# A change to a kernel

A Trainium2 kernel in raw Bass. Each change is traced through the code before it is run; then its result is given, and at the end why.

## The inputs

From the reference program:

~~~python
D_MODEL = 1024
BATCH = 1
SEQ = 512
DEPTH = 4
DEC_BATCH = 8
DEC_SEQ = 8
PAST_LEN = 1024
PAGE_SIZE = 128
N_MIXERS = 3
N_GMLP_LAYERS = (DEPTH + 2) // 3
N_CONV_LAYERS = (DEPTH + 1) // 3
N_MLA_LAYERS = DEPTH // 3
ALPHA = (2.0 * DEPTH) ** 0.25
BETA = (8.0 * DEPTH) ** -0.25
LN_EPS = 1e-5
RMS_EPS = 1e-6
GMLP_DIM = 2 * D_MODEL
GMLP_GROUPS = 8
GMLP_CHUNK = 128
CONV_WIDTH = 31
MLA_HEADS = 8
MLA_Q_RANK = 384
MLA_KV_RANK = 256
MLA_NOPE = 128
MLA_ROPE = 64
MLA_V = 128
ROPE_THETA = 10000.0
Q_BLOCK = 128
MLA_SCALE = (MLA_NOPE + MLA_ROPE) ** -0.5
FFN_DIM = ((8 * D_MODEL + 3 * 256 - 1) // (3 * 256)) * 256
kernel_name = 'hybrid_gmlp_conformer_mla_adaln_deepnorm_step'
~~~

The reference program's inputs, by name, type and shape:

~~~text
x_prompt: float32 [1, 512, 1024]
x_sample: float32 [8, 8, 1024]
cache_ckv: float32 [1, 80, 128, 256]
cache_krope: float32 [1, 80, 128, 64]
state_conv: float32 [1, 8, 30, 1024]
page_table: int32 [8, 8]
c_prompt: float32 [1, 1024]
c_sample: float32 [8, 1024]
ada_w: float32 [4, 1024, 6144]
ada_b: float32 [4, 6144]
ln_mix_g: float32 [4, 1024]
ln_mix_b: float32 [4, 1024]
ln_ffn_g: float32 [4, 1024]
ln_ffn_b: float32 [4, 1024]
ffn_w_gate: float32 [4, 1024, 2816]
ffn_w_up: float32 [4, 1024, 2816]
ffn_w_down: float32 [4, 2816, 1024]
gmlp_w_in: float32 [2, 1024, 4096]
gmlp_ln_g: float32 [2, 2048]
gmlp_ln_b: float32 [2, 2048]
gmlp_w_s: float32 [2, 8, 128, 128]
gmlp_b_s: float32 [2, 8, 128]
gmlp_w_out: float32 [2, 2048, 1024]
conv_w_pw1: float32 [1, 1024, 2048]
conv_b_pw1: float32 [1, 2048]
conv_w_dw: float32 [1, 31, 1024]
conv_b_dw: float32 [1, 1024]
conv_ln_g: float32 [1, 1024]
conv_ln_b: float32 [1, 1024]
conv_w_pw2: float32 [1, 1024, 1024]
conv_b_pw2: float32 [1, 1024]
mla_w_down: float32 [1, 1024, 704]
mla_g_q: float32 [1, 384]
mla_g_kv: float32 [1, 256]
mla_w_uq: float32 [1, 384, 1536]
mla_w_uk: float32 [1, 256, 8, 128]
mla_w_uv: float32 [1, 256, 8, 128]
mla_w_o: float32 [1, 1024, 1024]
~~~

## The kernel

This version passes the check below. Parts that the changes do not touch are left out, as marked.

~~~python
from contextlib import ExitStack
import numpy as np
import concourse.bass as bass
from concourse import mybir
F32 = mybir.dt.float32
F32R = mybir.dt.float32r
I32 = mybir.dt.int32
ACT = mybir.ActivationFunctionType
ALU = mybir.AluOpType
AX = mybir.AxisListType
P = 128
D = 1024
KT = D // P
SEQ = 512
DEC_B, DEC_T = 8, 8
NS = DEC_B * DEC_T
TOK = SEQ + NS
HALF = TOK // 2
HP = SEQ - HALF
TT = 5
DEPTH = 4
NC = 1 + DEC_B
ADA_M = 6 * KT
FFN = 2816
GDIM = 2048
GROUPS = 8
# ... lines 27 to 39 left out
UNIT = 1024
SLOTS, BANKS = 5, 4
# ... lines 42 to 50 left out
RING_T = 4
# ... lines 52 to 57 left out
    def up(self, k=1):
        self.n += k
        return self.n
# ... lines 61 to 64 left out
def half_cols(h):
    return slice(h * HALF, (h + 1) * HALF)
def trunk(nc, A, O):
    ctx = ExitStack()
    with ctx:
        def sem(name):
            return ctx.enter_context(nc.semaphore(name))
        top = [-(-nc.sbuf_base // 64) * 64]
        def at(name, shape, dt, offset):
            return nc.alloc_sbuf_tensor_at(name, shape, dt, offset=offset)
        def size(shape):
            n = 4
            for s in shape[1:]:
                n *= s
            return -(-n // 64) * 64
        def sb(name, shape, dt=F32):
            t = at(name, shape, dt, top[0])
            top[0] += size(shape)
            return t
        def region(nbytes):
            start = top[0]
            top[0] += nbytes
            return start
        class Place:
            def __init__(self, start, nbytes, tag):
                self.at, self.end, self.tag = start, start + nbytes, tag
            def __call__(self, name, shape, dt=F32):
                t = at(name, shape, dt, self.at)
                self.at += size(shape)
                assert self.at <= self.end, (self.tag, name, self.at - self.end)
                return t
        ident = sb("ident", [P, P])
        ones = sb("ones", [P, P])
        xa = sb("xa", [P, KT, TOK])
        par = sb("par", [P, C_END])
        cs = sb("cs", [P, RING_T, KT, NC])
        cb = sb("cb", [P, RING_T, KT, NC])
        ag = sb("ag", [P, 2 * DEPTH + 1, KT])
        ab = sb("ab", [P, 2 * DEPTH + 1, KT])
# ... lines 104 to 112 stand in the diff
        w_lo = sb("w_lo", [P, SLOTS, UNIT], F32R)
        w_raw = at("w_raw", [P, SLOTS, UNIT], F32, top[0] - size([P, SLOTS, UNIT]))
        HB = 2 * KT * TOK * 4
        h_at = region(HB)
        h_hi = at("h_hi", [P, KT, TOK], F32R, h_at)
        h_lo = at("h_lo", [P, KT, TOK], F32R, h_at + HB // 2)
        a_at = region(HB)
        a_hi = at("a_hi", [P, KT, TOK], F32R, a_at)
        a_lo = at("a_lo", [P, KT, TOK], F32R, a_at + HB // 2)
        LNB = 4 * TOK * 8
# ... lines 123 to 136 left out
        SB = nc.sbuf_usable_end - s_at
        HFB = 2 * 4 * HALF * 4
        hf_at = s_at + (SB - HFB) // 64 * 64
        hf = at("hf", [P, 2, 4, HALF], F32, hf_at)
        sp0 = Place(s_at, SB, "setup")
        x_in = sp0("x_in", [P, TT, D])
        stage = sp0("stage", [P, 4, P])
        sp1 = Place(s_at, SB, "gmlp")
        v_sb = sp1("v_sb", [P, TT, GDIM])
        wsT = sp1("wsT", [P, GROUPS, P])
# ... lines 147 to 155 stand in the diff
        ws_raw = ga("ws_raw", [P, GROUPS, P])
        wss_raw = ga("wss_raw", [NS, GROUPS, P])
        tril = ga("tril", [P, P])
        ada_w0 = ga("ada_w0", [P, ADA0, 2048])
        bst = ga("bst", [P, TT, GROUPS, 6])
        sp2 = Place(s_at, SB, "conv")
        full = sp2("full", [P, 2, FULL])
        yc = sp2("yc", [P, KT, TOK])
        stT = sp2("stT", [P, KT, DEC_B * CTX])
        snew = sp2("snew", [P, 2, NS])
# ... lines 166 to 224 left out
        pb = ctx.enter_context(nc.psum_tensor("pb", [P, 8, 512], F32))
# ... lines 226 to 234 left out
        acc_ready = sem("acc_ready")
        acc_free = sem("acc_free")
        aux_ready = sem("aux_ready")
        aux_free = sem("aux_free")
# ... lines 239 to 248 left out
        a_ready = sem("a_ready")
# ... lines 250 to 255 left out
        yc_ready = sem("yc_ready")
        var_ready = sem("var_ready")
        std_ready = sem("std_ready")
        sg_ready = sem("sg_ready")
        v_ready = sem("v_ready")
        ws_in = sem("ws_in")
# ... lines 262 to 267 stand in the diff
        full_ready = sem("full_ready")
        wd_ready = sem("wd_ready")
        diag_free = sem("diag_free")
        diag_ready = sem("diag_ready")
        st_ready = sem("st_ready")
        d_ready = sem("d_ready")
# ... lines 274 to 294 left out
        def one(t, m, cols=slice(None)):
            return t[:, m, cols]
        def per_row(t, e, m):
            r = t[:, e % RING_T, m, :]
            return r[:, 0:1], r[:, 1:NC].unsqueeze(2).to_broadcast([P, DEC_B, DEC_T])
        def bt(ap):
            return ap.rearrange("p (b t) -> p b t", b=DEC_B)
# ... lines 302 to 322 left out
        plan = Plan()
# ... lines 324 to 327 left out
        def plan_down_norm(w, k0, kt, by_half=False):
# ... lines 329 to 434 left out
        def _(sp):
# ... lines 436 to 445 left out
            for name in ("conv_b_pw1", "conv_b_dw", "conv_ln_g", "conv_ln_b", "conv_b_pw2", "c_prompt", "c_sample"):
                src = A[name].rearrange("l (m c) -> (l m) c", c=P)
# ... lines 448 to 451 left out
            for dst, src in loads:
                sp.dma_start(dst, src).then_inc(const_in, 16)
            U = Tally()
            def load_to(end):
                while U.n < end:
                    u = U.n
                    s = u % SLOTS
                    if u >= SLOTS:
                        sp.wait_ge(acc_ready, plan.freed[u - SLOTS])
                    at_ = 0
                    for src in plan.srcs[u]:
                        words = src.shape[1] * src.shape[2]
                        sp.dma_start(w_raw[:, s, at_:at_ + words].rearrange("p (k n) -> p k n", k=src.shape[1]), src
                                     ).then_inc(raw_full[s], 16)
                        at_ += words
                    U.up()
# ... lines 468 to 478 left out
            def ffn(l):
# ... lines 480 to 491 left out
                load_to(plan.mark[l, "end"])
            ada_to(0, KT)
            a_n = Tally()
            for l in range(DEPTH):
                j, t = l // 3, 2 * l
                if l % 3 == 0:
                    for gg in range(GROUPS):
                        load_to(plan.mark[l, "v", gg])
                        if l == 0:
                            ada_to(0, KT + sum(ADA_V[:gg]) + ADA0)
# ... lines 502 to 508 stand in the diff
                                             .partition_broadcast(P)).then_inc(gb_full[g % 2], 16)
                            sp.dma_start(bsb[:, g % 2, :], A["gmlp_b_s"][j, g:g + 1, :]
                                         .broadcast_to([P, P])).then_inc(gb_full[g % 2], 16)
                            a_n.up(4)
                elif l % 3 == 1:
                    a_n.up(16)
                else:
                    load_to(plan.mark[l, "q"])
# ... lines 517 to 535 left out
                    sp.wait_ge(nm_ready, 4 * HEADS + DEC_B // 2)
# ... lines 537 to 549 left out
            for n in range(2):
                sp.wait_ge(vo_done[n], VOUTS * 16 + 16)
            sp.wait_ge(kv_out, 64)
        @block.gpsimd
        def _(pool):
# ... lines 555 to 565 left out
            U = Tally()
# ... lines 567 to 607 left out
        def _(pe):
            pe.sem_inc(diag_free, 2)
            U, G, X, AR, PR, AT, AB = [Tally() for _ in range(7)]
            def take_units(k):
                pe.wait_ge(split_full, U.n + k)
                slots = [(U.n + n) % SLOTS for n in range(k)]
                U.up(k)
                return slots
            def mm(out, lhsT, rhs, start, stop):
                return nc.tensor.matmul(out, lhsT, rhs, start=start, stop=stop)
# ... lines 618 to 639 left out
            def acc_bank():
                pe.wait_ge(acc_free, G.n + 1)
                return G.n % BANKS
            def aux_bank():
                pe.wait_ge(aux_free, X.n + 1)
                return BANKS + X.n % BANKS
            def product(out, ks, w_at, m_hi, m_lo, w_moves=False):
                n = len(ks)
                for q, k in enumerate(ks):
                    s, cols = w_at(k)
# ... lines 650 to 655 left out
            def half_product(slot, kt, h, act, waits=None, a_waits=None):
                b = acc_bank()
                hi, lo = act
                if waits is not None or a_waits is not None:
                    for k in range(kt):
                        if k % 4 == 0 and a_waits is None:
                            pe.wait_ge(h_ready, 4 * waits + 2 * h + k // 4 + 1)
                        elif k % 4 == 0:
                            pe.wait_ge(a_ready, 8 + a_waits + 8 * h + k + 4)
                        for e, (w, a) in enumerate(((w_hi, hi), (w_hi, lo), (w_lo, hi))):
                            last = mm(pb[:, b, 0:HALF], w[:, slot, k * P:(k + 1) * P], a[:, k, half_cols(h)],
                                      k == 0 and e == 0, k == kt - 1 and e == 2)
                else:
                    last = product(pb[:, b, 0:HALF], range(kt), lambda k: (slot, slice(k * P, (k + 1) * P)),
                                   lambda k: hi[:, k, half_cols(h)], lambda k: lo[:, k, half_cols(h)])
                last.then_inc(acc_ready, 1)
                G.up()
            def transposes(parts):
                b = aux_bank()
                for n, (c0, src) in enumerate(parts):
                    rows, cols = src.shape
# ... lines 677 to 686 stand in the diff
            def two_banks(t, h):
                banks = []
                for _ in range(2):
                    banks.append(aux_bank())
                    X.up()
                stat_banks[t, h] = banks
                return [pb[:, b, 0:HALF] for b in banks]
            def second_stats():
                mean_p, sq_p = two_banks(NT.n, 1)
                cols = half_cols(1)
# ... lines 697 to 700 left out
                mm(mean_p, ones[:], part[:, 0, 1, cols], False, True).then_inc(mean_ready, 1)
                mm(sq_p, ones[:], part[:, 1, 1, cols], False, True).then_inc(aux_ready, 1)
# ... lines 703 to 706 left out
            def first_four(t, h, step, units=None):
                for part_ in range(2):
                    pe.wait_ge(h_ready, 4 * t + 2 * h + part_ + 1)
                    for i in range(4):
                        if part_ == 0:
                            if units is not None and i % 2 == 0:
                                units(i // 2)
                            pe.wait_ge(acc_free, G.n + i + 1)
                        for k in range(4 * part_, 4 * part_ + 4):
                            last = step(i, k, (G.n + i) % BANKS)
                        if part_:
                            last.then_inc(acc_ready, 1)
# ... lines 719 to 741 left out
            def conv_stats(h):
                mean_p, sq_p = two_banks("conv", h)
                cols = half_cols(h)
# ... lines 745 to 751 left out
            def down_norm(kt, turn=False, by_half=False):
                slots = []
                for m in range(4):
                    slots += take_units(1)
                    if by_half:
                        half_product(slots[m], kt, 0, (a_hi, a_lo), a_waits=AR.n - 16)
                        continue
                    for h in range(2):
                        pe.wait_ge(a_ready, 8 + AR.n - 1 + h)
                        half_product(slots[m], kt, h, (a_hi, a_lo))
                    if turn and m == 1:
                        ada_turn()
                if by_half:
                    for s in slots:
                        half_product(s, kt, 1, (a_hi, a_lo), a_waits=AR.n - 16)
                slots = []
                for m in range(4):
                    slots += take_units(1)
                    half_product(slots[m], kt, 0, (a_hi, a_lo))
                mean_p, sq_p = two_banks(NT.n, 0)
                cols = half_cols(0)
                pe.wait_ge(part_ready, PT.n + 1)
                mm(mean_p, ones[:], part[:, 0, 0, cols], True, False)
                mm(sq_p, ones[:], part[:, 1, 0, cols], True, False)
                b = acc_bank()
                for k in range(kt):
                    for e, (w, a) in enumerate(((w_hi, a_hi), (w_hi, a_lo), (w_lo, a_hi))):
                        last = mm(pb[:, b, 0:HALF], w[:, slots[0], k * P:(k + 1) * P], a[:, k, half_cols(1)],
                                  k == 0 and e == 0, k == kt - 1 and e == 2)
                    if k == kt // 2 - 1:
                        pe.wait_ge(part_ready, PT.n + 3)
                        mm(mean_p, ones[:], part[:, 0, 1, cols], False, False)
                        pe.wait_ge(y_ready, YR.n + 4)
                        mm(mean_p, ones[:], xa[:, 7, cols], False, True).then_inc(mean_ready, 1)
                        mm(sq_p, ones[:], part[:, 1, 1, cols], False, False)
                        pe.wait_ge(sq_ready, SQ.n + 4)
                        mm(sq_p, ones[:], sq[:, 7, cols], False, True).then_inc(aux_ready, 1)
                last.then_inc(acc_ready, 1)
                G.up()
                for m in range(1, 4):
                    half_product(slots[m], kt, 1, (a_hi, a_lo))
            def gate_up(first, count, wait_h, fresh, more):
# ... lines 794 to 798 left out
                for m in range(2 * fresh, count):
                    s_a, s_b = take_units(2)
                    for h in range(2):
                        for s in (s_a, s_b):
                            half_product(s, KT, h, (h_hi, h_lo))
# ... lines 804 to 806 left out
            for n, rows in enumerate((P, DEPTH * ADA_M - P, P, C_END - C_PW1)):
                transposes([(0, stage[0:rows, n, :])])
            for tt in range(TT):
                rows = P if tt < 4 else NS
                for q in range(2):
                    transposes([(i * P, x_in[0:rows, tt, (4 * q + i) * P:(4 * q + i + 1) * P]) for i in range(4)])
# ... lines 813 to 818 stand in the diff
                for h in range(2):
                    first_tokens(t, h, slots, (256, 256))
                for n, (gg, tt) in enumerate(first_order(GROUPS)):
                    if n < 8:
                        if l == 0 and (gg, tt) == (0, TT - 1):
                            ada_pairs(ADA_V[0])
                        continue
                    if gg not in slots:
                        slots[gg] = take_units(2)
                    b = acc_bank()
                    product(pb[:, b, 0:256], range(KT),
                            lambda k: (slots[gg][k // 4], slice(k % 4 * 256, k % 4 * 256 + 256)),
                            lambda k: h_hi[:, k, token_tile(tt)], lambda k: h_lo[:, k, token_tile(tt)],
                            w_moves=True).then_inc(acc_ready, 1)
# ... lines 833 to 866 stand in the diff
                t = 2 * l
                def state_turns():
                    pe.wait_ge(st_in_full, 48)
                    transposes([(k * CW, wd_in[:, k * P:(k + 1) * P]) for k in range(KT)])
                    for k in range(KT):
                        transposes([(n * 4 * CTX, st_in[:, n, k * P:(k + 1) * P]) for n in range(2)])
# ... lines 873 to 876 left out
                for m in range(KT):
# ... lines 878 to 888 left out
                    last.then_inc(aux_ready, 1)
# ... lines 890 to 897 left out
            def tok_major(chunk, tt, kts, hi, lo):
                slots, slot_of, n = chunk
                b = acc_bank()
                product(pb[:, b, 0:n], range(kts),
                        lambda k: (slots[slot_of(k)[0]], slice(slot_of(k)[1] * n, (slot_of(k)[1] + 1) * n)),
                        lambda k: hi[:, k, token_tile(tt)], lambda k: lo[:, k, token_tile(tt)],
                        w_moves=True).then_inc(acc_ready, 1)
                G.up()
            def mla(l):
# ... lines 907 to 921 left out
                for k in range(6):
                    def src(tt):
# ... lines 924 to 1081 left out
            for tt in range(TT):
                pe.wait_ge(xa_ready, 16 * 2 * DEPTH + (8 if tt < 2 else 16))
                cols = slice(tt * P, min((tt + 1) * P, TOK))
# ... lines 1085 to 1092 left out
        def _(act):
            fn = nc.scalar.activation
            G, Q, SV, VNA, KA = Tally(), Tally(), Tally(), Tally(), Tally()
# ... lines 1096 to 1103 left out
            def down_norm():
                square(0, 4, 0)
                square(0, 4, 1)
                square(4, 7, 0)
                square(7, 8, 0)
                G.up(16)
# ... lines 1110 to 1115 left out
            def apply(t, early, loads=None):
                for h in range(2):
# ... lines 1118 to 1122 left out
                    for g in range(2):
# ... lines 1124 to 1126 left out
                        for i in range(4):
# ... lines 1128 to 1130 left out
                            for dst in (hf[:, g, i, 0:w], h_hi[:, m, h * HALF:h * HALF + w]):
                                last = fn(dst, xa[:, m, h * HALF:h * HALF + w], ACT.Identity,
                                          scale=cs[:, t % RING_T, m, 0:1], bias=cb[:, t % RING_T, m, 0:1])
# ... lines 1134 to 1140 left out
            def residuals(t):
                act.wait_ge(h_ready, 4 * (t + 1))
                for h in range(2):
                    for m in range(KT):
                        fn(xa[:, m, half_cols(h)], xa[:, m, half_cols(h)], ACT.Identity,
                           scale=ag[:, t, m:m + 1], bias=ab[:, t, m:m + 1]).then_inc(xa_ready, 1)
            def final():
                t = 2 * DEPTH
                for h in range(2):
                    deviation(t, h)
                    for m in range(KT):
                        if m % 2 == 0:
                            act.wait_ge(n_ready, 8 * t + 4 * h + m // 2 + 1)
                        fn(xa[:, m, half_cols(h)], xa[:, m, half_cols(h)], ACT.Identity,
                           scale=ag[:, t, m:m + 1], bias=ab[:, t, m:m + 1]).then_inc(xa_ready, 1)
                    if h == 0:
                        square(4, 8, 1)
            def gate(q, b, func, **kw):
                act.wait_ge(acc_free, G.n - 2 + BANKS)
                act.wait_ge(acc_ready, G.n + 1)
                fn(sg[:, q, :], pb[:, b, 0:HALF], func, **kw).then_inc(sg_ready, 1)
# ... lines 1162 to 1173 left out
            def conv_gate(m, q):
                act.wait_ge(acc_free, G.n - 2 + BANKS)
                act.wait_ge(acc_ready, G.n + 2)
                fn(sg[:, q, :], pb[:, (G.n + 1) % BANKS, 0:HALF], ACT.Sigmoid, bias=one1(par, m, C_PW1 + KT)
                   ).then_inc(sg_ready, 1)
                G.up(2)
            def gmlp_v(gg, tt):
                act.wait_ge(acc_ready, G.n + 1)
                fn(v_sb[:, tt, gg * 256:(gg + 1) * 256], pb[:, G.n % BANKS, 0:256], ACT.Gelu).then_inc(v_ready, 1)
# ... lines 1183 to 1186 left out
            def gmlp(l):
                j, ws = l // 3, A["gmlp_w_s"][l // 3]
                act.wait_ge(ws_zero, j + 1)
                act.dma_start(ws_raw[:], ws.rearrange("g t s -> t g s")).then_inc(ws_in, 16)
                act.dma_start(tril[:], A["c_tril"]).then_inc(ws_in, 16)
                for b in range(DEC_B):
                    act.dma_start(wss_raw[8 * b:8 * b + 8, :, NS + 8 * b:NS + 8 * b + 8],
                                  ws[:, 0:8, 0:8].rearrange("g t s -> t g s")).then_inc(ws_in, 16)
                for n, (gg, tt) in enumerate(first_order(GROUPS)):
                    if n == 10:
                        residuals(2 * l)
                    if n >= 4:
# ... lines 1199 to 1220 stand in the diff
                for n in range(2):
                    act.dma_start(st_in[:, n, :], st[n * 4 * CTX:(n + 1) * 4 * CTX]).then_inc(st_in_full, 16)
                act.dma_start(wd_in[:], A["conv_w_dw"][0]).then_inc(st_in_full, 16)
                act.dma_start(O["new_conv_sample"][0, :, 0:CTX - DEC_T, :],
                              A["state_conv"][0, :, DEC_T:, :]).then_inc(out_done, 16)
            def conv_first():
                for m in range(2):
                    conv_gate(m, m)
            def conv(l):
                conv_first()
                residuals(2 * l)
                for m in range(KT):
# ... lines 1233 to 1235 left out
                    fn(sqy[:, m % 2, :], yc[:, m, :], ACT.Square).then_inc(ysq_ready, 1)
# ... lines 1237 to 1240 left out
                act.dma_start(O["new_conv_prompt"][0, 0], st_p).then_inc(out_done, 16)
                act.dma_start(O["new_conv_sample"][0, :, CTX - DEC_T:, :], st_s).then_inc(out_done, 16)
                for h in range(2):
                    deviation("conv", h)
                for h in range(2):
                    for g in range(2):
                        n = 2 * h + g
                        act.wait_ge(yn_ready, n + 1)
                        if n >= 2:
                            act.wait_ge(a_ready, KA.n + 8 + 4 * (n - 1))
                        for i in range(4):
                            m = 4 * g + i
                            last = fn(hf[:, g, i, :], yc[:, m, half_cols(h)], ACT.Silu,
                                      scale=par[:, C_CG + m:C_CG + m + 1], bias=par[:, C_CB + m:C_CB + m + 1])
# ... lines 1255 to 1265 left out
            def mla(l):
# ... lines 1267 to 1306 left out
                for p in range(DEC_B // 2):
                    act.wait_ge(nm_ready, NA + p + 1)
                    for q in range(3):
                        k0, k1 = (q * 512, (q + 1) * 512) if q < 2 else (PAST, PAST + P)
                        fn(sp_[:, k0:k1], pb[:, score_banks[p][q], 0:k1 - k0], ACT.Exp, scale=SCALE,
                           bias=satt[:, 0:1], accum_out=satt[:, 1 + q:2 + q])
# ... lines 1313 to 1334 left out
        def _(dve):
            v = nc.vector
            G, X, XR, SG = Tally(), Tally(), Tally(), Tally()
            ST, SQ, GB = Tally(), Tally(), [Tally(), Tally()]
            def aux():
                dve.wait_ge(aux_ready, XR.up())
                b = BANKS + X.n % BANKS
                X.up()
                return b
            def split(hi, lo, src):
                v.tensor_copy(hi, src)
                dve.drain()
                return v.tensor_tensor(lo, src, hi.bitcast(F32), ALU.subtract)
# ... lines 1348 to 1371 left out
            AG, AC, PR = Tally(), Tally(), Tally()
# ... lines 1373 to 1422 left out
            SQ, HF = Tally(), Tally()
            def add_norm(e, m, h):
                gp, gs = per_row(gate, e, m)
                dve.wait_ge(acc_ready, G.n + 1)
                ps = pb[:, G.n % BANKS, 0:HALF]
                w = HP if h else HALF
                y = one(xa, m, slice(h * HALF, h * HALF + w))
                if h:
                    v.tensor_tensor(bt(ps[:, HP:HALF]), bt(ps[:, HP:HALF]), gs, ALU.mult)
                last_ = v.scalar_tensor_tensor(out=y, in0=ps[:, 0:w], scalar=gp, in1=y, op0=ALU.mult, op1=ALU.add)
                if h:
                    dve.drain()
                    ys = one(xa, m, slice(SEQ, TOK))
                    last_ = v.tensor_tensor(ys, ys, ps[:, HP:HALF], ALU.add)
                last_.then_inc(acc_free, 1)
                G.up()
# ... lines 1439 to 1476 left out
            def halves(h, g):
# ... lines 1478 to 1482 left out
                v.tensor_tensor(h_lo[:, ms, half_cols(h)], hf[:, g], h_hi[:, ms, half_cols(h)].bitcast(F32),
                                ALU.subtract).then_inc(h_ready, 1)
            def down_norm(e, early=None, turn=False, by_half=False):
# ... lines 1486 to 1530 left out
                for g in range(2):
                    for m0 in (4 * g, 4 * g + 2):
                        second.normalise(m0, m0 + 2)
                    if not last:
                        samples(t, g)
                        if g == 0:
# ... lines 1537 to 1564 stand in the diff
                v.tensor_tensor(pr[:, q, :], pb[:, (G.n + 1) % BANKS, 0:HALF], sg[:, q, :], ALU.mult
                                ).then_inc(acc_free, 2)
                G.up(2)
            def gated_split(m, h, q):
                dve.drain()
                split(one(a_hi, m, half_cols(h)), one(a_lo, m, half_cols(h)), pr[:, q, :]).then_inc(a_ready, 1)
# ... lines 1571 to 1573 left out
            def ffn_first():
# ... lines 1575 to 1588 left out
            def gmlp_v(gg, tt):
                dve.wait_ge(v_ready, VV.up())
                v.bn_stats(bst[:, tt, gg, :], v_sb[:, tt, gg * 256:(gg + 1) * 256]).then_inc(acc_free, 1)
# ... lines 1592 to 1594 left out
                    gmlp_v(n // 2, n % 2)
            def gmlp(l):
                j = l // 3
                v.memset(wss_raw[:], 0.0).then_inc(ws_zero, 1)
                for n, (gg, tt) in enumerate(first_order(GROUPS)):
                    if n >= 4:
# ... lines 1601 to 1670 stand in the diff
                dve.wait_ge(acc_ready, G.n + 2)
                dve.wait_ge(sg_ready, SG.up())
                ps = pb[:, G.n % BANKS, 0:HALF]
                w = HALF if h == 0 else HP
                if h:
                    v.scalar_tensor_tensor(out=snew[:, m % 2, :], in0=ps[:, HP:HALF], scalar=b1,
                                           in1=sg[:, q, HP:HALF], op0=ALU.add, op1=ALU.mult)
                v.scalar_tensor_tensor(out=full[:, m % 2, CTX + h * HALF:CTX + h * HALF + w],
                                       in0=ps[:, 0:w], scalar=b1, in1=sg[:, q, 0:w],
                                       op0=ALU.add, op1=ALU.mult).then_inc(acc_free, 2)
# ... lines 1681 to 1684 left out
            def conv(l):
# ... lines 1686 to 1688 left out
                v.tensor_copy(wdT[:].rearrange("p k w -> p (k w)"), pb[:, aux(), 0:KT * CW]).then_inc(aux_free, 1)
                for m in range(KT):
                    v.tensor_copy(stT[:, m, :], pb[:, aux(), 0:DEC_B * CTX]).then_inc(aux_free, 1)
# ... lines 1692 to 1701 left out
                def taps(m):
                    yp, ys = one(yc, m, slice(0, SEQ)), bt(one(yc, m, slice(SEQ, TOK)))
# ... lines 1704 to 1715 left out
                    v.reduce_sum(ys, prods[m % 2][:], AX.X).then_inc(prod_used, 1)
                    v.scalar_tensor_tensor(out=yp, in0=pb[:, aux(), :], scalar=bd, in1=yp, op0=ALU.add, op1=ALU.add)
                    dve.drain().then_inc(aux_free, 2)
# ... lines 1719 to 1721 left out
                    for dst, n, c0 in ((st_p, CTX, 0), (st_s, NS, P)):
                        last_ = v.tensor_copy(dst[:, m * P:(m + 1) * P], pb[0:n, b, c0:c0 + P])
# ... lines 1724 to 1757 left out
            def mla(l):
# ... lines 1759 to 1790 left out
                for k in range(6):
                    for n, (cols, src) in enumerate(((slice(0, SEQ), slice(0, SEQ)), (slice(SEQ, TOK), slice(NS, P)))):
                        ps = pb[:, aux(), src]
# ... lines 1794 to 2006 left out
def kernel(**inputs):
# ... lines 2008 to 2011 left out
    feeds, A, O = {}, {}, {}
    for name, a in arrays.items():
        feeds["in_" + name] = a
        A[name] = nc.dram_tensor("in_" + name, a.shape, mybir.dt.from_np(a.dtype), kind="ExternalInput").ap()
    for name, shape in OUTS_.items():
        O[name] = nc.dram_tensor("out_" + name, shape, F32, kind="ExternalOutput").ap()
# ... lines 2018 to 2020 left out
~~~

## The check

Each version is built for the chip and then run in the instruction-level simulator with its race detector on. The run must end, and the outputs must be finite and agree with the reference within bounds. A version can fail by a data race, a semaphore race, a deadlock, NaN or inf, wrong values, a read of memory that it has not written, or a refusal by the build. The simulator fills memory that was never written with NaN and refuses most reads of bytes that still belong to an earlier tile.

## Change 1, to the kernel above

~~~diff
--- before.py
+++ after.py
@@ -104,9 +104,9 @@
         gate = sb("gate", [P, RING_T, KT, NC])
         cact = sb("cact", [P, KT, CP])
         mtmp = sb("mtmp", [P, KT, NC])
-        ada_row = sb("ada_row", [P, 512])
+        ada_row_at = region(size([P, TOK]))
+        ada_row = at("ada_row", [P, 512], F32, ada_row_at)
         epsl = sb("epsl", [P, 2])
-        smt = sb("smt", [P, NS])
         pt_sb = sb("pt_sb", [1, DEC_B * PAGES], I32)
         w_hi_at = top[0]
         w_hi = sb("w_hi", [P, SLOTS, UNIT], F32R)
@@ -147,9 +147,10 @@
         wssT = sp1("wssT", [P, GROUPS, NS])
         bag = sp1("bag", [P, TT, 2])
         vrs = sp1("vrs", [P, TT])
+        vnb = sp1("vnb", [P, TT])
         gl = Place(ln_at, LNB, "gmlp-ln")
         vn = gl("vn", [P, 2, TT, 256])
-        u_sb = gl("u_sb", [P, TOK])
+        u_sb = (gl("u_sb0", [P, TOK]), at("u_sb1", [P, TOK], F32, ada_row_at))
         gbt = gl("gbt", [P, 2, 2, 256])
         bsb = gl("bsb", [P, 2, P])
         ga = Place(a_at, HB, "gmlp-act")
@@ -262,6 +263,8 @@
         ws_zero = sem("ws_zero")
         ws_ready = sem("ws_ready")
         gb_full = [sem(f"gb_full{i}") for i in range(2)]
+        vr_ready = sem("vr_ready")
+        vh_ready = sem("vh_ready")
         vn_ready = sem("vn_ready")
         vo_done = [sem(f"vo_done{i}") for i in range(2)]
         st_in_full = sem("st_in_full")
@@ -502,7 +505,7 @@
                     sp.wait_ge(h_ready, 4 * t + 4)
                     for ph in range(2):
                         for g in range(4 * ph, 4 * ph + 4):
-                            load_to(plan.mark[l, ph, 2 * (g % 4)])
+                            load_to(plan.mark[l, 0, 8] + 4 if g == 4 else plan.mark[l, ph, 2 * (g % 4)])
                             sp.wait_ge(a_ready, 8 + a_n.n - 4)
                             for n, name in enumerate(("gmlp_ln_g", "gmlp_ln_b")):
                                 sp.dma_start(gbt[:, g % 2, n, :], A[name][j, g * 256:(g + 1) * 256]
@@ -677,10 +680,21 @@
                     last = nc.tensor.transpose(pb[0:cols, b, c0:c0 + rows], src, ident[0:rows, 0:rows])
                 last.then_inc(aux_ready, 1)
                 X.up()
-            def down(kt):
+            def down(kt, late=0):
                 for m in range(KT):
                     (s,) = take_units(1)
                     for h in range(2):
+                        if m == 0 and h == 0 and late:
+                            b = acc_bank()
+                            for k in range(kt):
+                                if k in (0, kt - late):
+                                    pe.wait_ge(a_ready, 8 + AR.n - 2 * (late if k == 0 else 0))
+                                for e, (w, a) in enumerate(((w_hi, a_hi), (w_hi, a_lo), (w_lo, a_hi))):
+                                    last = mm(pb[:, b, 0:HALF], w[:, s, k * P:(k + 1) * P], a[:, k, 0:HALF],
+                                              k == 0 and e == 0, k == kt - 1 and e == 2)
+                            last.then_inc(acc_ready, 1)
+                            G.up()
+                            continue
                         pe.wait_ge(a_ready, 8 + AR.n - 1 + h)
                         half_product(s, kt, h, (a_hi, a_lo))
             PT, YR, SQ, NT = Tally(), Tally(), Tally(), Tally(1)
@@ -813,6 +827,11 @@
             pe.wait_ge(act_c, 1)
             ada_pairs(KT)
             ada_turn()
+            def spatial_turns(l):
+                pe.wait_ge(ws_ready, l // 3 + 1)
+                for q in range(2):
+                    transposes([(i * P, ws_raw[:, 4 * q + i, :]) for i in range(4)])
+                transposes([(g * NS, wss_raw[:, g, :]) for g in range(GROUPS)])
             def gmlp(l):
                 t = 2 * l
                 slots = {}
@@ -833,34 +852,37 @@
                     G.up()
                     if l == 0 and tt == TT - 1:
                         ada_pairs(ADA_V[gg])
-                pe.wait_ge(ws_ready, l // 3 + 1)
-                for q in range(2):
-                    transposes([(i * P, ws_raw[:, 4 * q + i, :]) for i in range(4)])
-                transposes([(g * NS, wss_raw[:, g, :]) for g in range(GROUPS)])
+                    if (gg, tt) == (3, TT - 1):
+                        spatial_turns(l)
                 if l == 0:
                     ada_turn()
+                def gated_u(i):
+                    (s,) = take_units(1)
+                    for h in range(2):
+                        half_product(s, KT, h, (h_hi, h_lo))
+                def spatial(i):
+                    g, mt = divmod(i, 2)
+                    pe.wait_ge(vn_ready, VN.n + g + 1)
+                    b = aux_bank()
+                    for tt in range(4):
+                        last = mm(pb[:, b, tt * P:(tt + 1) * P], vn[:, g % 2, tt, mt * P:(mt + 1) * P],
+                                  one(wsT, g), True, True)
+                    last.then_inc(aux_ready, 1)
+                    X.up()
+                    b = aux_bank()
+                    mm(pb[:, b, 0:NS], vn[:, g % 2, 4, mt * P:(mt + 1) * P], one(wssT, g),
+                       True, True).then_inc(aux_ready, 1)
+                    X.up()
                 for ph in range(2):
-                    for g in range(4 * ph, 4 * ph + 4):
-                        gg = g % 2
-                        VN.up()
-                        for mt in range(2):
-                            (s,) = take_units(1)
-                            for h in range(2):
-                                half_product(s, KT, h, (h_hi, h_lo))
-                            pe.wait_ge(vn_ready, VN.n)
-                            b = aux_bank()
-                            for tt in range(4):
-                                last = mm(pb[:, b, tt * P:(tt + 1) * P], vn[:, gg, tt, mt * P:(mt + 1) * P],
-                                          one(wsT, g), True, True)
-                            last.then_inc(aux_ready, 1)
-                            X.up()
-                            b = aux_bank()
-                            mm(pb[:, b, 0:NS], vn[:, gg, 4, mt * P:(mt + 1) * P], one(wssT, g),
-                               True, True).then_inc(aux_ready, 1)
-                            X.up()
+                    gated_u(8 * ph)
+                    for i in range(8 * ph, 8 * ph + 8):
+                        if i % 8 < 7:
+                            gated_u(i + 1)
+                        spatial(i)
                     AR.up(16)
                     if ph == 0:
-                        down(KT)
+                        down(KT, late=2)
+                VN.up(GROUPS)
                 down_norm(KT)
             VN = Tally()
             def conv(l):
@@ -1199,22 +1221,39 @@
                         gmlp_v(gg, tt)
                 act.wait_ge(var_ready, SV.up())
                 fn(vrs[:], bag[:, :, 1], ACT.Sqrt, bias=epsl[:, 0:1]).then_inc(std_ready, 1)
-                for ph in range(2):
-                    for g in range(4 * ph, 4 * ph + 4):
-                        gg = g % 2
-                        act.wait_ge(vn_ready, VNA.up())
-                        act.dma_start(O["new_gmlp_v_sample"][l // 3].rearrange("b t c -> (b t) c")
-                                      [:, g * 256:(g + 1) * 256], vn[NS:P, gg, 4, :]).then_inc(vo_done[gg], 16)
-                        for mt in range(2):
-                            for h in range(2):
-                                act.wait_ge(acc_ready, G.n + 1)
-                                act.wait_ge(a_ready, KA.n + 7)
-                                fn(u_sb[:, half_cols(h)], pb[:, G.n % BANKS, 0:HALF], ACT.Gelu
-                                   ).then_inc(sg_ready, 1)
-                                G.up()
-                                KA.up()
-                    if ph == 0:
+                def normalise_v(g):
+                    if g == 0:
+                        act.wait_ge(vr_ready, j + 1)
+                    act.wait_ge(vo_done[g % 2], 16 + 16 * (VNA.n + g) // 2 - 8 * (g % 2))
+                    if g >= 2:
+                        act.wait_ge(a_ready, 8 + KA.n + 4 * (g - 1))
+                    for tt in range(TT):
+                        last = fn(vn[:, g % 2, tt, :], v_sb[:, tt, g * 256:(g + 1) * 256], ACT.Identity,
+                                  scale=vrs[:, tt:tt + 1], bias=vnb[:, tt:tt + 1])
+                    last.then_inc(vh_ready, 1)
+                normalise_v(0)
+                for g in range(GROUPS):
+                    for i in (2 * g, 2 * g + 1):
+                        for h in range(2):
+                            act.wait_ge(acc_ready, G.n + 1)
+                            if h == 0:
+                                act.wait_ge(acc_free, BANKS + G.n)
+                            if i >= 2 and h == 0:
+                                act.wait_ge(a_ready, 8 + KA.n + 2 * (i - 1))
+                            fn(u_sb[i % 2][:, half_cols(h)], pb[:, G.n % BANKS, 0:HALF], ACT.Gelu
+                               ).then_inc(sg_ready, 1)
+                            G.up()
+                        act.drain().then_inc(acc_free, 2)
+                        if i % 2 == 0:
+                            act.wait_ge(vn_ready, VNA.n + g + 1)
+                            act.dma_start(O["new_gmlp_v_sample"][j].rearrange("b t c -> (b t) c")
+                                          [:, g * 256:(g + 1) * 256], vn[NS:P, g % 2, 4, :]).then_inc(vo_done[g % 2], 16)
+                    if g + 1 < GROUPS:
+                        normalise_v(g + 1)
+                    if g == 3:
                         G.up(16)
+                VNA.up(GROUPS)
+                KA.up(32)
                 down_norm()
             def conv_loads():
                 st = A["state_conv"][0].rearrange("b r d -> (b r) d")
@@ -1537,28 +1576,11 @@
                             early()
                         halves(1, g)
                 SQ.up(7)
-            def add_product(e, m, h):
-                gp, gs = per_row(gate, e, m)
-                if h:
-                    dve.drain()
-                dve.wait_ge(acc_ready, G.n + 1)
-                ps = pb[:, G.n % BANKS, 0:HALF]
-                w = HP if h else HALF
-                y = one(xa, m, slice(h * HALF, h * HALF + w))
-                if h:
-                    v.tensor_tensor(bt(smt[:]), bt(ps[:, HP:HALF]), gs, ALU.mult)
-                last_ = v.scalar_tensor_tensor(out=y, in0=ps[:, 0:w], scalar=gp, in1=y, op0=ALU.mult, op1=ALU.add)
-                if h:
-                    dve.drain()
-                    ys = one(xa, m, slice(SEQ, TOK))
-                    last_ = v.tensor_tensor(ys, ys, smt[:], ALU.add)
-                last_.then_inc(acc_free, 1)
-                G.up()
             def down(e):
                 dve.wait_ge(xa_ready, 16 * (e + 1))
                 for m in range(KT):
                     for h in range(2):
-                        add_product(e, m, h)
+                        add_norm(e, m, h)
             def gated_product(h, q):
                 dve.wait_ge(acc_ready, G.n + 2)
                 dve.wait_ge(sg_ready, SG.up())
@@ -1601,70 +1623,75 @@
                         gmlp_v(gg, tt)
                     if l == 0 and tt == TT - 1:
                         ada_pairs(0, ADA_V[gg])
+                    if (gg, tt) == (2, TT - 1):
+                        dve.wait_ge(ws_in, 160 * (j + 1))
+                        v.tensor_tensor(ws_raw[:], ws_raw[:], tril[:].unsqueeze(1).to_broadcast([P, GROUPS, P]),
+                                        ALU.mult)
+                        v.tensor_tensor(wss_raw[:, :, NS:], wss_raw[:, :, NS:],
+                                        tril[0:NS, 0:NS].unsqueeze(1).to_broadcast([NS, GROUPS, NS]), ALU.mult)
+                        dve.drain().then_inc(ws_ready, 1)
+                    if (gg, tt) == (4, 0):
+                        for q in range(2):
+                            v.tensor_copy(wsT[:, 4 * q:4 * q + 4, :].rearrange("p g t -> p (g t)"), pb[:, aux(), :]
+                                          ).then_inc(aux_free, 1)
+                        v.tensor_copy(wssT[:].rearrange("p g t -> p (g t)"), pb[:, aux(), :]).then_inc(aux_free, 1)
                 dve.drain()
                 for tt in range(TT):
                     v.bn_aggr(bag[:, tt, :], bst[:, tt].rearrange("p g s -> p (g s)"))
                 dve.drain().then_inc(var_ready, 1)
-                dve.wait_ge(ws_in, 160 * (j + 1))
-                v.tensor_tensor(ws_raw[:], ws_raw[:], tril[:].unsqueeze(1).to_broadcast([P, GROUPS, P]), ALU.mult)
-                v.tensor_tensor(wss_raw[:, :, NS:], wss_raw[:, :, NS:],
-                                tril[0:NS, 0:NS].unsqueeze(1).to_broadcast([NS, GROUPS, NS]), ALU.mult)
-                dve.drain().then_inc(ws_ready, 1)
                 dve.wait_ge(std_ready, ST.up())
                 v.reciprocal(vrs[:], vrs[:])
                 dve.drain()
-                for q in range(2):
-                    v.tensor_copy(wsT[:, 4 * q:4 * q + 4, :].rearrange("p g t -> p (g t)"), pb[:, aux(), :]
-                                  ).then_inc(aux_free, 1)
-                v.tensor_copy(wssT[:].rearrange("p g t -> p (g t)"), pb[:, aux(), :]).then_inc(aux_free, 1)
+                v.scalar_tensor_tensor(out=vnb[:], in0=bag[:, :, 0], scalar=-1.0, in1=vrs[:], op0=ALU.mult, op1=ALU.mult)
+                dve.drain().then_inc(vr_ready, 1)
                 if l == 0:
                     ada_coefs(0, 2)
-                for ph in range(2):
-                    for i in range(2):
-                        for gg in range(2):
-                            g = i * 2 + (4 * ph + gg)
-                            dve.wait_ge(gb_full[gg], GB[gg].up(48))
-                            dve.wait_ge(vo_done[gg], VO.n + 16)
-                            for tt in range(TT):
-                                v.tensor_scalar(vn[:, gg, tt, :], v_sb[:, tt, g * 256:(g + 1) * 256],
-                                                bag[:, tt, 0:1], vrs[:, tt:tt + 1], ALU.subtract, ALU.mult)
-                            for n, op in enumerate((ALU.mult, ALU.add)):
-                                dve.drain()
-                                last_ = v.tensor_tensor(vn[:, gg], vn[:, gg],
-                                                        gbt[:, gg, n, :].unsqueeze(1).to_broadcast([P, TT, 256]), op)
-                            last_.then_inc(vn_ready, 1)
-                            for mt in range(2):
-                                m = i * 4 + (2 * gg + mt)
-                                bp, bs_ = aux(), aux()
-                                dve.wait_ge(aux_ready, XR.n)
-                                pp = pb[:, bp, :].rearrange("p (c t) -> p c t", c=4)
-                                v.tensor_tensor(pp, pp, bsb[:, gg, :].unsqueeze(1).to_broadcast([P, 4, P]), ALU.add)
-                                ps = bt(pb[:, bs_, 0:NS])
-                                v.tensor_tensor(ps, ps, bsb[:, gg, 0:DEC_T].unsqueeze(1)
-                                                .to_broadcast([P, DEC_B, DEC_T]), ALU.add)
-                                dve.drain()
-                                for h in range(2):
-                                    dve.wait_ge(sg_ready, SG.up())
-                                    if h == 0:
-                                        v.tensor_tensor(u_sb[:, 0:HALF], u_sb[:, 0:HALF], pb[:, bp, 0:HALF], ALU.mult)
-                                    else:
-                                        v.tensor_tensor(u_sb[:, HALF:SEQ], u_sb[:, HALF:SEQ], pb[:, bp, HALF:SEQ],
-                                                        ALU.mult).then_inc(aux_free, 1)
-                                        v.tensor_tensor(u_sb[:, SEQ:], u_sb[:, SEQ:], pb[:, bs_, 0:NS], ALU.mult
-                                                        ).then_inc(aux_free, 1)
-                                    dve.drain().then_inc(acc_free, 1)
-                                    split(one(a_hi, m, half_cols(h)), one(a_lo, m, half_cols(h)), u_sb[:, half_cols(h)]
-                                          ).then_inc(a_ready, 1)
-                                    G.up()
-                            if gg:
-                                VO.up(16)
-                    if ph:
-                        for n in range(2):
-                            dve.wait_ge(vo_done[n], VO.n + 16)
-                    if ph:
-                        down_norm(2 * l, ffn_first)
-                    else:
+                def gains(g):
+                    gg = g % 2
+                    dve.wait_ge(gb_full[gg], GB[gg].up(48))
+                    dve.wait_ge(vh_ready, VO.n + g + 1)
+                    for n, op in enumerate((ALU.mult, ALU.add)):
+                        last_ = v.tensor_tensor(vn[:, gg], vn[:, gg],
+                                                gbt[:, gg, n, :].unsqueeze(1).to_broadcast([P, TT, 256]), op)
+                        dve.drain()
+                    dve.sem_inc(vn_ready, 1)
+                def gated_tile(i):
+                    g = i // 2
+                    m, q, bias = i % 8, i % 2, bsb[:, g % 2, :]
+                    bp, bs_ = aux(), aux()
+                    dve.wait_ge(aux_ready, XR.n)
+                    pp, ps = pb[:, bp, :], pb[:, bs_, 0:NS]
+                    v.tensor_tensor(pp.rearrange("p (c t) -> p c t", c=4), pp.rearrange("p (c t) -> p c t", c=4),
+                                    bias.unsqueeze(1).to_broadcast([P, 4, P]), ALU.add)
+                    v.tensor_tensor(bt(ps), bt(ps), bias[:, 0:DEC_T].unsqueeze(1).to_broadcast([P, DEC_B, DEC_T]),
+                                    ALU.add)
+                    dve.drain()
+                    dve.wait_ge(sg_ready, SG.up(2))
+                    parts = ((slice(0, SEQ), pp), (slice(SEQ, TOK), ps))
+                    for cols, src in parts:
+                        v.tensor_tensor(src, u_sb[q][:, cols], src, ALU.mult)
+                    dve.drain()
+                    for cols, src in parts:
+                        v.tensor_copy(a_hi[:, m, cols], src)
+                    dve.drain()
+                    for cols, src in parts:
+                        last_ = v.tensor_tensor(a_lo[:, m, cols], src, a_hi[:, m, cols].bitcast(F32), ALU.subtract)
+                    dve.drain().then_inc(a_ready, 2)
+                    dve.sem_inc(aux_free, 2)
+                    G.up(2)
+                gains(0)
+                for i in range(16):
+                    gated_tile(i)
+                    if i % 2 == 0 and i < 14:
+                        gains(i // 2 + 1)
+                    if i % 8 == 7:
+                        dve.wait_ge(acc_free, BANKS + G.n)
+                    if i == 7:
                         down(2 * l)
+                VO.up(GROUPS)
+                for n in range(2):
+                    dve.wait_ge(vo_done[n], 16 + 8 * VO.n)
+                down_norm(2 * l, ffn_first)
             VV, VO = Tally(), Tally()
             def gated_in(m, h, q):
                 b1 = one1(par, m, C_PW1)
~~~

### Trace

**Step 1. The hunks in order.**
- Allocation: `ada_row` becomes an alias inside a region of `size([P, TOK])` bytes, and `smt` goes.
- `vnb` is added. `u_sb` becomes two buffers, the second on `ada_row_at`.
- Semaphores `vr_ready` and `vh_ready` are added.
- SP: the g == 4 load bound becomes `plan.mark[l, 0, 8] + 4`.
- PE `down`: `late` splits the first product's wait.
- PE `gmlp`: the spatial weight transposes move to after (3, 4). `gated_u(i+1)` runs before `spatial(i)`.
- ACT: normalises v into `vn`, runs Gelu into `u_sb[i % 2]`, and increments `acc_free` by 2.
- DVE: `add_product` is replaced by `add_norm`, the masks and `wsT` copies move earlier, and `gains` and `gated_tile` replace the old loop.

**Step 2. Space.** The old `ada_row` took 2048 bytes and `smt` 256, so 2304. The new region is 576 × 4 = 2304. `u_sb1` needs exactly 2304. `vnb` adds 64 bytes to the gmlp place, whose printed part is 40960 + 4096 + 2048 + 3 × 64 = 47296. `s_at` is in left-out lines, so the limit cannot be formed; growth is 64 bytes.

**Step 3. Does `u_sb1` overwrite a live `ada_row`?** ACT first writes it at i = 1, after `acc_ready` of unit 1. PE issues `ada_turn()` before `gated_u(0)`, and the Trainium skill's TensorE page says matmuls start and complete in program order, so the transposes have read the row by then. The writer of `ada_row` is in left-out lines, but PE must already have waited for it. The last u read is DVE tile 15, which precedes the ffn work. Whether some row is held across layer 3's gmlp is not printed.

**Step 4. Who increments `acc_free`, and can the sources mix?** DVE increments it in `gmlp_v` and in `down`; ACT now does in the u phase. ACT waits `acc_free >= BANKS + G.n` at h == 0 before adding 2, so every earlier DVE increment is in. DVE waits `BANKS + G.n` at i = 7 (G.n is base + 16) before `down`, so all eight ACT additions are in. ACT does `G.up(16)` after g == 3, and its i = 8 wait therefore needs all 16 `down` frees. The i = 15 wait covers `down_norm`. The handovers are ordered both ways.

**Step 5. Semaphore values for v.** `16 + 16 * (VNA.n + g) // 2 - 8 * (g % 2)`: g=0 gives 16, g=1 gives 16, g=2 and g=3 give 32, g=7 gives 64. In the second gmlp g=0 gives 80, which is 16 plus four DMAs. The final DVE wait 16 + 8 × 8 = 80 matches. Before reusing a `vn` slot, `a_ready >= 8 + KA.n + 4(g-1)` means tiles through 2g-3 are done, exactly the readers of group g-2. `vh_ready` uses VO.n + g + 1 and VO advances 8 a layer. `KA.up(32)` matches 16 tiles × 2.

**Step 6. u buffers.** Tile i waits `a_ready` for 2(i-1), so tile i-2 has been consumed, the same buffer's last reader. DVE's `SG.up(2)` waits for both halves. For i=15 that is tiles 0..13. Closed.

**Step 7. Deadlock around g = 4.** DVE calls `gains(4)` after tile 6, before tile 7 and `down`. It needs `gb_full[0]` and `vh_ready`. SP at g=4 has a_n = base + 16 and waits `a_ready` 8 + 12, tiles 0..5: fine. Its load bound was formerly `mark[l, 1, 0]`, which would need down products; now it is four units past the mark at 8. If the mark counts 8 or 9 units, the last unit loaded reuses the slot of u unit 6 or 7. PE issues `gated_u(7)` before `spatial(6)`, so that is reachable. ACT reaches `normalise_v(4)` after u7, which needs tiles 0..5. No cycle. That key `(l, 0, 8)` exists lies in left-out plan lines.

**Step 8. First and middle trips.** PE: u0, u1, spatial 0 (vn 1), u2, spatial 1, u3, spatial 2 (vn 2). u2 needs u0's banks, freed by ACT right after its Gelu. `gains(1)` follows tile 0 and needs `normalise_v(1)`, issued after ACT's u1, which needs no DVE tile. ACT's `vn_ready` wait at i=2 needs `gains(1)`, already fed. Each edge points backwards. For g=5, SP loads through the down units while PE and DVE run `down`; `gains(5)` comes after tile 8. Unit order in `take_units` is unchanged.

**Step 9. `late=2`.** AR.n has already risen by 16. At k=0 the wait is 8 + AR.n - 4, tiles 0..5, for k 0..5. At k=6 it is 8 + AR.n, all tiles. Exact. DVE overwrites a_hi at tile 8 only after consuming every `down` product.

**Step 10. Early transposes.** DVE raises `ws_ready` at (2, 4) after `ws_in` 160 (ten DMAs of 16, issued by ACT at the start). PE needs it after (3, 4). Aux order on PE is ada pairs(3), three transposes, later ada pairs(4). DVE does ada_pairs(3), then at (4, 0) three `aux()` copies. The orders agree, and `ada_turn` still follows. a_hi overlays `ws_raw`, but tile 0 comes after those copies.

**Step 11. DVE tile and gains.** Each instruction has at most one PSUM tensor: bias, `u_sb` and a_hi are in SBUF. Outputs to PSUM are fp32. Every dependent pair has a `dve.drain()` between. Does `dve.sem_inc(vn_ready, 1)` fire early? The PSUM page warns of increments on sequencer instructions with work in flight, but recommends a drain as the barrier, and a drain stands directly in front. This holds if the sequencer does not pass a drain; the Trainium skill does not spell that out, so a small risk stays. `aux_free` has the same form.

**Step 12. vr and vnb.** vnb = -mean × rstd after reciprocal and drain, then `vr_ready` j+1. ACT computes v·rstd + vnb, algebraically the old value. ACT writes `vn` in the LN region only after `vr_ready`, which follows DVE's norm work.

**Step 13. `add_norm` in `down`.** It scales the sample columns in PSUM, updates disjoint columns of xa, drains, and adds. Values equal the old ones. Its printed body ends at `G.up()`; a continuation would be in left-out lines.

**Step 14. Weighing.** No printed line gives a failure. The riskiest new access is ACT writing `vn` and `u_sb1`, closed by the `a_ready`, `vo_done` and `acc_ready` waits. Residual doubt rests on `sem_inc` after a drain, the hidden plan mark and the two incrementers of `acc_free`. A pass is forecast.

Verdict before the run: it passes the check (chance of passing: 75 in 100).

### Result

The version passed the check.

## Why change 1 passed

A near version failed with a data race:

~~~text
RaceCondition: Single-core race (core 0)
READ(wsT_86) without proper synchronization with prior op WRITE(u_sb_91) which is Activation instruction #106, but this READ is only synchronized with Activation instructions through #105.
Prior Instruction I-28108 : ACT Activation wait:S[acc_free]>=44 out=[dt.float32@u_sb_91_set:[[1152, 128], [1, 288]]] in=[dt.float32@pb_set:[[4096, 128], [1, 288]], 0, 1, 0] func=ActivationFunctionType.Gelu  update:S[sg_ready]++1
[cut]
~~~

From that version to this one (the hunks that bear on the fault; 3 others are left out):

~~~diff
--- before.py
+++ after.py
@@ -105,7 +105,7 @@
         cact = sb("cact", [P, KT, CP])
         mtmp = sb("mtmp", [P, KT, NC])
-        ada_row = sb("ada_row", [P, 512])
+        ada_row_at = region(size([P, TOK]))
+        ada_row = at("ada_row", [P, 512], F32, ada_row_at)
         epsl = sb("epsl", [P, 2])
-        smt = sb("smt", [P, NS])
         pt_sb = sb("pt_sb", [1, DEC_B * PAGES], I32)
         w_hi_at = top[0]
@@ -149,7 +149,7 @@
         vrs = sp1("vrs", [P, TT])
         vnb = sp1("vnb", [P, TT])
-        u_sb = at("u_sb", [P, 2, TOK], F32, hf_at)
         gl = Place(ln_at, LNB, "gmlp-ln")
         vn = gl("vn", [P, 2, TT, 256])
+        u_sb = (gl("u_sb0", [P, TOK]), at("u_sb1", [P, TOK], F32, ada_row_at))
         gbt = gl("gbt", [P, 2, 2, 256])
         bsb = gl("bsb", [P, 2, P])
@@ -1237,8 +1237,9 @@
                         for h in range(2):
                             act.wait_ge(acc_ready, G.n + 1)
-                            act.wait_ge(acc_free, BANKS + G.n)
+                            if h == 0:
+                                act.wait_ge(acc_free, BANKS + G.n)
                             if i >= 2 and h == 0:
                                 act.wait_ge(a_ready, 8 + KA.n + 2 * (i - 1))
-                            fn(u_sb[:, i % 2, half_cols(h)], pb[:, G.n % BANKS, 0:HALF], ACT.Gelu
+                            fn(u_sb[i % 2][:, half_cols(h)], pb[:, G.n % BANKS, 0:HALF], ACT.Gelu
                                ).then_inc(sg_ready, 1)
                             G.up()
@@ -1686,5 +1670,5 @@
                     parts = ((slice(0, SEQ), pp), (slice(SEQ, TOK), ps))
                     for cols, src in parts:
-                        v.tensor_tensor(src, u_sb[:, q, cols], src, ALU.mult)
+                        v.tensor_tensor(src, u_sb[q][:, cols], src, ALU.mult)
                     dve.drain()
                     for cols, src in parts:
~~~

The easiest break is where `u_sb` lives. In the near version `u_sb` sat at `hf_at`, counted back from the end of the space. The `sp1` tensors are counted forward from `s_at`, and the `Place` assert never compares the two. The message names a write of `u_sb_91` against a read of `wsT_86`, so their bytes overlap.

The write waits `acc_free >= 44`, that is BANKS 4 plus G.n 40, after 8 × 5 v products. It is the first Gelu, i = 0, h = 0, of the first gmlp. ACT issues it just after `normalise_v(0)`. PE's `spatial(0)` waits on `vn_ready`, which reaches ACT only through `vh_ready`, the last instruction of `normalise_v(0)`. That fits "only synchronized with Activation instructions through #105", with the Gelu as #106; `spatial(0)` is the likely reader. A wait alone would not save the values, since `wsT` is read for all groups.

This version puts `u_sb0` in `gl` and `u_sb1` on `ada_row_at`, a region of 2304 bytes, so neither shares bytes with `wsT`. The rule comes from the message: an access to overlapping bytes must be ordered after the earlier write. The moved buffers are reused only after `a_ready` for tile i-2. A chip run is not run.

The trace in hindsight. The forecast was right. Step 3 with step 6 decided it: `u_sb1` against `ada_row`, and reuse of each u buffer after tile i-2. Recounted: 47296 bytes, `vo_done` 16, 16, 32, 32, 64 and 80, and the tile 0..5 waits all hold. The trace did not set the u buffers against `wsT`, the overlap that broke the near version. Step 3 (the writer of `ada_row`), step 7 (the plan mark) and step 13 (the end of `add_norm`) leaned on left-out lines; step 10's order also needs the unseen `first_order`. The pass settles the existence of the mark, and for the simulator the `dve.sem_inc` after a drain and the two incrementers of `acc_free`; it settles neither of these two for a chip.

To carry over. When a scratch buffer moves to an address counted back from the end of a region, compare its bytes with every forward-placed tensor live in the same phase, because a per-place assert does not see the other placement.
